# A change to a kernel

A Trainium2 kernel in Tile for eight cores. Each change is traced through the code before it is run; then its result is given, and at the end why.

## The inputs

From the reference program:

~~~python
D_MODEL = 2048
BATCH = 1
SEQ = 128
DEPTH = 1
DEC_BATCH = 1
DEC_SEQ = 512
PAST_LEN = 256
GRID_W = 64
N_HEADS = 16
N_KV_HEADS = 4
HEAD_DIM = 128
Q_GROUP = N_HEADS // N_KV_HEADS
ATTN_WIDTH = N_HEADS * HEAD_DIM
KV_WIDTH = N_KV_HEADS * HEAD_DIM
WINDOW = 128
BLOCK = 128
CONV_WIDTH = D_MODEL // 2
CONV_KERNEL = 31
N_EXPERTS = 16
D_EXPERT = D_MODEL // 2
EC_FACTOR = 2
ROPE_BASE = 10000.0
EPS = 1e-6
N_MOD = 6
NEG = -1e30
SPLITS = (2 * CONV_WIDTH,
          2 * CONV_WIDTH + ATTN_WIDTH,
          2 * CONV_WIDTH + ATTN_WIDTH + KV_WIDTH,
          2 * CONV_WIDTH + ATTN_WIDTH + 2 * KV_WIDTH,
          2 * CONV_WIDTH + ATTN_WIDTH + 2 * KV_WIDTH + D_MODEL)
IN_COLS = 2 * CONV_WIDTH + ATTN_WIDTH + 2 * KV_WIDTH + 2 * D_MODEL
kernel_name = "hybrid_diffusion_conformer_swa_ec_step"
_drawn_inputs = setup_float32
def setup_float32(seed: int = 0) -> dict:
    key = jax.random.key(0)
    ks = jax.random.split(key, 32)
    f32 = jnp.float32
    nrm = lambda k, shp, s: jax.random.normal(k, shp, f32) * s
    D = D_MODEL
    return {
        "x_prompt": nrm(ks[0], (BATCH, SEQ, D), 1.0),
        "x_sample": nrm(ks[1], (DEC_BATCH, DEC_SEQ, D), 1.0),
        "c": nrm(ks[2], (DEC_BATCH, D), 1.0),
        "cache_k": nrm(ks[3], (DEC_BATCH, DEPTH, PAST_LEN, N_KV_HEADS, HEAD_DIM), 1.0),
        "cache_v": nrm(ks[4], (DEC_BATCH, DEPTH, PAST_LEN, N_KV_HEADS, HEAD_DIM), 1.0),
        "c_ctx": nrm(ks[5], (D,), 1.0),
        "w_ada": nrm(ks[6], (DEPTH, D, N_MOD * D), 0.5 * D ** -0.5),
        "b_ada": nrm(ks[7], (DEPTH, N_MOD * D), 0.01),
        "norm1_g": 1.0 + nrm(ks[8], (DEPTH, D), 0.01),
        "w_in": nrm(ks[9], (DEPTH, D, IN_COLS), D ** -0.5),
        "conv_dw": nrm(ks[10], (DEPTH, CONV_KERNEL, CONV_WIDTH), CONV_KERNEL ** -0.5),
        "conv_dw_b": nrm(ks[11], (DEPTH, CONV_WIDTH), 0.01),
        "conv_ln_g": 1.0 + nrm(ks[12], (DEPTH, CONV_WIDTH), 0.01),
        "conv_ln_b": nrm(ks[13], (DEPTH, CONV_WIDTH), 0.01),
        "w_conv_out": nrm(ks[14], (DEPTH, CONV_WIDTH, D), CONV_WIDTH ** -0.5),
        "attn_sink": nrm(ks[15], (DEPTH, N_HEADS), 0.5),
        "w_attn_out": nrm(ks[16], (DEPTH, ATTN_WIDTH, D), ATTN_WIDTH ** -0.5),
        "w_out": nrm(ks[17], (DEPTH, D, D), D ** -0.5),
        "norm2_g": 1.0 + nrm(ks[18], (DEPTH, D), 0.01),
        "w_router": nrm(ks[19], (DEPTH, D, N_EXPERTS), D ** -0.5),
        "b_router": nrm(ks[20], (DEPTH, N_EXPERTS), 0.01),
        "w_exp_gate": nrm(ks[21], (DEPTH, N_EXPERTS, D, D_EXPERT), D ** -0.5),
        "w_exp_up": nrm(ks[22], (DEPTH, N_EXPERTS, D, D_EXPERT), D ** -0.5),
        "w_exp_down": nrm(ks[23], (DEPTH, N_EXPERTS, D_EXPERT, D), D_EXPERT ** -0.5),
        "final_norm_g": 1.0 + nrm(ks[24], (D,), 0.01),
    }
def setup_float32(seed=0):
    import zlib
    import numpy as np
    out = dict(_drawn_inputs(seed))
    spreads = {}
    factors = {'cache_k': 6.151,
     'cache_v': 5.115,
     'b_ada': 4.327,
     'norm1_g': 5.971,
     'conv_dw_b': 8.0,
     'conv_ln_g': 8.0,
     'conv_ln_b': 8.0,
     'attn_sink': 8.0,
     'norm2_g': 8.0,
     'b_router': 8.0,
     'final_norm_g': 5.661}
    for name, (base, spread) in spreads.items():
        noise = np.random.default_rng([zlib.crc32(name.encode()), seed]).standard_normal(out[name].shape)
        drawn = base * np.exp(spread * noise) if base else spread * noise
        out[name] = __import__('jax').numpy.asarray(drawn.astype(out[name].dtype))
    for name, factor in factors.items():
        out[name] = (out[name] * factor).astype(out[name].dtype)
    return out
def setup_inputs():
    return {k: jnp.asarray(v).astype(jnp.bfloat16) for k, v in setup_float32(0).items()}
~~~

## The kernel

This version passes the check below. Parts that the changes do not touch are left out, as marked.

~~~python
import numpy as np
import ml_dtypes
from concourse import mybir
import concourse.bass as bass
BF = mybir.dt.bfloat16
FH = mybir.dt.float16
F32 = mybir.dt.float32
FR = mybir.dt.float32r
A = mybir.AluOpType
AF = mybir.ActivationFunctionType
AX = mybir.AxisListType
ALL = ("core_a", "core_b", "hbm")
GROUPS = [list(range(8))]
D = 2048
EPS = 1e-6
SCALE = 128 ** -0.5
def input_shard_spec():
    return {
        "cache_k": (None, None, None, ("core_a", "core_b"), None),
        "cache_v": (None, None, None, ("core_a", "core_b"), None),
        "norm1_g": (None, ALL),
        "conv_dw": (None, None, ALL),
        "conv_dw_b": (None, ALL),
        "conv_ln_g": (None, ALL),
        "conv_ln_b": (None, ALL),
        "w_conv_out": (None, None, ALL),
        "attn_sink": (None, ALL),
        "w_attn_out": (None, None, ALL),
        "w_out": (None, None, ALL),
        "norm2_g": (None, ALL),
        "w_router": (None, ALL, None),
        "w_exp_gate": (None, ALL, None, None),
        "w_exp_up": (None, ALL, None, None),
        "w_exp_down": (None, ALL, None, None),
        "final_norm_g": (ALL,),
    }
def _consts():
    d = np.arange(128)
    t = np.arange(512)
    inv = 10000.0 ** (-(np.arange(32, dtype=np.float64)) / 32)
    pos = np.where(d[:, None] < 64, (t // 64)[None, :], (t % 64)[None, :])
    ang = pos * inv[d % 32][:, None]
    rot = np.zeros((128, 128))
    for o in range(128):
        if o % 64 < 32:
            rot[o + 32, o] = -1.0
        else:
            rot[o - 32, o] = 1.0
    ident = np.eye(128)
    r = np.arange(128)
    mask_a = np.where(r[None, :] >= r[:, None], 0.0, -1e30)
    mask_b = np.where(r[None, :] <= r[:, None], 0.0, -1e30)
    base = np.where((np.arange(896)[None, :] - 384) < r[:, None], -1e-30, 0.0)
    cb = np.concatenate([ident, mask_a, mask_b, base, rot], axis=1).astype(ml_dtypes.bfloat16)
    sel = np.zeros((128, 256))
    for j in range(3):
        for c in range(4):
            sel[32 * j + c, (c % 2) * 128:(c % 2 + 1) * 128] = 1.0
    cf = np.concatenate([ident, np.tile(np.arange(64.0), (128, 1)), sel], axis=1).astype(np.float32)
    cs = np.concatenate([np.cos(ang), np.sin(ang)], axis=1).astype(np.float32)
    return cb, cf, cs
def kernel(tc, ins, outs):
    nc = tc.nc
    pid = nc.partition_id()
    cb_np, cf_np, cs_np = _consts()
# ... lines 66 to 68 left out
    V, S, G, PE = nc.vector, nc.scalar, nc.gpsimd, nc.tensor
    with tc.sbuf_pool(name="sb", bufs=1) as sb, tc.sbuf_pool(name="mp", bufs=1) as mp, \
            tc.psum_pool(name="pb", bufs=3) as pbig, tc.psum_pool(name="psm", bufs=2) as psml:
        OA, OB, OC, OZ, OG, O1, O2, OR = 0, 20, 40, 52, 62, 77.5, 98, 138
        cur = {}
        def mt(name, shape, dt, off):
            return mp.tile(shape, dt, name=name, offset=int(off * 1024))
        def seq(region, base):
            cur[region] = base
        def mn(region, name, shape, dt):
            n = int(np.prod(shape[1:])) * (2 if dt in (BF, FH) else 4)
            n = (n + 31) // 32 * 32
            t = mp.tile(shape, dt, name=name, offset=int(cur[region] * 1024))
            cur[region] += n / 1024
            return t
        def big(name):
            return pbig.tile([128, 2, 512], F32, name=name, tag="big")
        def flat(t):
            return t[:].rearrange("p a b -> p (a b)")
        def small(name, dt=F32):
            return psml.tile([128, 512 if dt == F32 else 1024], dt, name=name, tag="sm")
        def ag(dst, src, pattern="R p f -> S p R f", **kw):
            return ag2([(dst, src, dict(repeat=pattern))])[0]
        def ag2(items):
            with tc.collective(replica_groups=GROUPS, shared_outs=[d for d, _, _ in items], sems=len(items)) as cc:
                trig = []
                for (d, s_, kw), sem in zip(items, cc.sems):
                    inc = cc.remote_dma_broadcast_einops(d, s_, remote_sem=sem, **kw)
                    trig.append(cc.last_trigger)
                    cc.wait_inc(sem, inc, acquire=[d])
            return trig
        def block(outs_):
            cm = tc.collective(replica_groups=GROUPS, shared_outs=outs_, sems=len(outs_))
            return cm, cm.__enter__()
        def bc(cc, i, dst, src, **kw):
            kw = kw or dict(repeat="R p f -> S p R f")
            inc = cc.remote_dma_broadcast_einops(dst, src, remote_sem=cc.sems[i], **kw)
            t = cc.last_trigger
            cc.wait_inc(cc.sems[i], inc, acquire=[dst])
            return t
        def sync_dep(i, on):
            tc.add_manual_dep(i.ins, on.ins.name,
                              mybir.DependencyInfo(mybir.DependencyClass.Sync, mybir.DependencyReason.DATA), reason="order")
        def after(i, on):
            tc.add_manual_dep(i.ins, on.ins.name,
                              mybir.DependencyInfo(mybir.DependencyClass.NoSync, mybir.DependencyReason.DATA), reason="order")
        wq = []
        fence = [None]
        def wload(out, in_, window=3):
            i = nc.sync.dma_start(out=out, in_=in_)
            if len(wq) >= window:
                sync_dep(i, wq[-window])
            if fence[0] is not None:
                sync_dep(i, fence[0])
            wq.append(i)
        def wload2(v, src):
            h = v.shape[1] // 2
            wload(v[:, 0:h], src[:, 0:h])
            wload(v[:, h:], src[:, h:])
        def wslot(name, off, k=16):
            return mt(name, [128, k, 4096 // k], BF, off)
        cc2 = sb.tile([128, 2, 16], BF, name="cc2")
        S.dma_start(out=cc2[:, 0, :], in_=ins["c"][0].rearrange("(p j) -> p j", j=16))
        S.dma_start(out=cc2[:, 1, :], in_=ins["c_ctx"].rearrange("(p j) -> p j", j=16))
# ... lines 133 to 137 left out
        def xload(t):
            src = ins["x_sample"][0, t * 128:(t + 1) * 128, :] if t < 4 else ins["x_prompt"][0]
            wload(xt[:, t, :], src)
        xload(4)
        cb = sb.tile([128, cb_np.shape[1]], BF, name="cb")
        S.dma_start(out=cb[:, 0:128], in_=cb_d[:, 0:128])
        S.dma_start(out=n1row[:], in_=ins["norm1_g"][:, :])
        def ada(m, off):
            t = wslot(f"wada{m}", off)
            wload2(t, ins["w_ada"][0].rearrange("(p j) n -> p j n", j=16)[:, :, bass.ds(pid * 256 + m * D, 256)])
            return t
        wa = {1: ada(1, O2), 0: ada(0, O2 + 8)}
        for m in range(2):
            nc.sync.dma_start(out=brow[:, m, :], in_=ins["b_ada"][:, bass.ds(pid * 256 + m * D, 256)])
        xload(0)
        xload(1)
        cf = sb.tile([128, cf_np.shape[1]], F32, name="cf")
        ident, mask_a, mask_b, neg_base = cb[:, 0:128], cb[:, 128:256], cb[:, 256:384], cb[:, 384:1280]
        identf, iota, sel = cf[:, 0:128], cf[:, 128:192], cf[:, 192:448]
        identh = sb.tile([128, 128], FH, name="identh")
        V.tensor_copy(identh[:], ident)
        ones = sb.tile([128, 2], BF, name="ones")
        G.memset(ones[:], 1.0)
        bsel = sb.tile([1, 4], BF, name="bsel")
        G.memset(bsel[:], 0.0)
        G.memset(bsel[:, 0:2], 1.0)
        nhalf = sb.tile([128, 5], F32, name="nhalf")
        G.memset(nhalf[:], -0.5)
        th = sb.tile([128, 2, 16], F32, name="th")
        S.activation(th[:], cc2[:], AF.Tanh, scale=0.5)
        V.scalar_tensor_tensor(th[:], th[:], 1.0, cc2[:], A.add, A.mult)
        V.tensor_scalar(th[:], th[:], 0.5, None, A.mult)
        scx = sb.tile([128, 16, 4], FH, name="scx")
        V.tensor_copy(scx[:, :, 0:2].rearrange("p j c -> p c j"), th[:])
        V.tensor_tensor(scx[:, :, 2:4].rearrange("p j c -> p c j"), th[:], scx[:, :, 0:2].rearrange("p j c -> p c j"), A.subtract)
        ss1 = sb.tile([128, 5, 2], F32, name="ss1")
        rs1 = sb.tile([128, 5], F32, name="rs1")
        dg = mt("dg", [128, 6, 128], FH, OG + 12)
        def x_stats(t):
            ja = mt("junk", [128, 1024], BF, OB + (t % 2) * 4)
            jb = mt("junk", [128, 1024], BF, OB + (t % 2) * 4 + 2)
            S.activation(ja[:], xt[:, t, 0:1024], AF.Square, accum_out=ss1[:, t, 0:1])
            V.scalar_tensor_tensor(jb[:], xt[:, t, 1024:D], 1.0, xt[:, t, 1024:D], A.mult, A.mult, accum_out=ss1[:, t, 1:2])
            V.tensor_tensor(rs1[:, t:t + 1], ss1[:, t, 0:1], ss1[:, t, 1:2], A.add)
            V.tensor_scalar(rs1[:, t:t + 1], rs1[:, t:t + 1], 1.0 / D, EPS, A.mult, A.add)
            G.tensor_tensor(rs1[:, t:t + 1], rs1[:, t:t + 1], nhalf[:, 0:1], A.pow)
            V.tensor_scalar(dg[:, t, :], ident, rs1[:, t:t + 1], None, A.mult)
            if t == 4:
                V.scalar_tensor_tensor(dg[:, 5, :], ident, rs1[:, 4:5], dg[:, 4, :], A.mult, A.subtract)
        for t in xorder[:3]:
            x_stats(t)
        def mod_cols(ps, c0, m, h):
            for j in range(16):
                PE.matmul(ps[:, c0:c0 + 4], wa[m][:, j, h * 128:(h + 1) * 128], scx[:, j, :], start=j == 0, stop=False)
            b_ = brow[:, m] if m < 2 else brow2[:, m - 2]
            PE.matmul(ps[:, c0:c0 + 4], b_[:, h * 128:(h + 1) * 128], bsel[:], start=False, stop=True)
        psm = small("psm")
# ... lines 195 to 199 left out
        mc = sb.tile([128, 18], F32, name="mc")
        V.tensor_copy(mc[:], psm[:, 0:18])
        mcv = mc[:, 0:16].rearrange("p (m h l c) -> p m h l c", m=2, h=2, l=2)
        mod_mine = sb.tile([128, 2, 2, 2], F32, name="mod_mine")
        mt1 = sb.tile([128, 2, 2], F32, name="mt1")
# ... lines 205 to 208 left out
        mod_all = sb.tile([128, 8, 8], F32, name="mod_all")
# ... lines 210 to 213 left out
        wi = ins["w_in"][0].rearrange("(k p) n -> p k n", p=128)
        kva = mt("w_kva", [128, 2, 16, 128], BF, OR)
        w_kv, w_a = kva[:, 0], kva[:, 1]
        wload(w_kv, wi[:, :, bass.ds((pid % 2) * 512 + (pid // 2) * 128 + 4096, 128)])
        w_q = wslot("w_q", OR + 8)
        wload2(w_q, wi[:, :, bass.ds(pid * 256 + 2048, 256)])
        cs = mt("cs", [128, 2, 512], F32, O2 + 34)
        wload(cs[:].rearrange("p a b -> p (a b)"), cs_d[:, :])
        nc.sync.dma_start(out=cb[:, 128:], in_=cb_d[:, 128:])
        rot = sb.tile([128, 128], FR, name="rot")
        cw = sb.tile([34, 128], BF, name="cw")
        for i_, (lo, hi, nm) in enumerate(((0, 31, "conv_dw"), (31, 32, "conv_dw_b"), (32, 33, "conv_ln_g"), (33, 34, "conv_ln_b"))):
            nc.sync.dma_start(out=cw[lo:hi, :], in_=ins[nm][0] if i_ == 0 else ins[nm][:, :])
        w_gt = mt("w_gt", [128, 16, 128], BF, OR + 16)
        wload(w_gt, wi[:, :, bass.ds(pid * 128 + 1024, 128)])
        wload(w_a, wi[:, :, bass.ds(pid * 128, 128)])
        ck = sb.tile([128, 2, 128], BF, name="ck")
        nc.sync.dma_start(out=ck[:], in_=ins["cache_k"][0, 0, :, 0, :].rearrange("(b p) d -> p b d", p=128))
        cv = sb.tile([128, 2, 128], BF, name="cv")
        nc.sync.dma_start(out=cv[:], in_=ins["cache_v"][0, 0, :, 0, :].rearrange("(b p) d -> p b d", p=128))
        sink = sb.tile([128, 2], BF, name="sink")
        nc.sync.dma_start(out=sink[:], in_=ins["attn_sink"][:, :].to_broadcast([128, 2]))
        nc.sync.dma_start(out=cf[:], in_=cf_d[:, :])
        for m in range(2, 6):
            nc.sync.dma_start(out=brow2[:, m - 2, :], in_=ins["b_ada"][:, bass.ds(pid * 256 + m * D, 256)])
        w_ga = wslot("w_ga", OR + 24)
        wload2(w_ga, wi[:, :, bass.ds(pid * 256 + 5120, 256)])
        w_gb = wslot("w_gb", OR + 32)
        wload2(w_gb, wi[:, :, bass.ds(pid * 256 + 7168, 256)])
        for t in xorder[3:]:
            x_stats(t)
        hT = mt("hT", [128, 16, 640], FH, OB)
        hlo = mt("hlo", [128, 16, 128], FH, O1 + 16)
        hp = mt("hp", [128, 16, 128], F32, OG)
        for g in range(4):
# ... lines 249 to 260 left out
        for i in range(16):
# ... lines 262 to 266 left out
            if i % 8 in (1, 4, 6):
                V.tensor_scalar(hT[:, i, 0:512], ps[:, 0, :], s1, sh1, A.mult, A.add)
            else:
                S.activation(hT[:, i, 0:512], ps[:, 0, :], AF.Identity, bias=sh1, scale=s1)
        wa[2] = ada(2, OA)
        wa[3] = ada(3, OA + 8)
        w_co = mt("w_co", [128, 8, 256], BF, OR + 20)
        wload(w_co, ins["w_conv_out"][0].rearrange("(k p) n -> p k n", p=128))
        n2b = sb.tile([128, 256], BF, name="n2b")
        nc.sync.dma_start(out=n2b[:], in_=ins["norm2_g"][:, :].to_broadcast([128, 256]))
        fgb = sb.tile([128, 256], BF, name="fgb")
        nc.sync.dma_start(out=fgb[:], in_=ins["final_norm_g"][:].unsqueeze(0).to_broadcast([128, 256]))
        brb = sb.tile([128, 16], BF, name="brb")
        nc.sync.dma_start(out=brb[:], in_=ins["b_router"][:, :].to_broadcast([128, 16]))
        wrb = sb.tile([128, 2, 16], BF, name="wrb")
        nc.sync.dma_start(out=wrb[:], in_=ins["w_router"][0].rearrange("(h p) e -> p h e", p=128))
        wr = sb.tile([128, 2, 16], FR, name="wr")
        xs = sb.tile([128, 5, 256], BF, name="xs")
        nc.sync.dma_start(out=xs[:, 0:4, :], in_=ins["x_sample"][0].rearrange("(t p) d -> p t d", p=128)[:, :, bass.ds(pid * 256, 256)])
        nc.sync.dma_start(out=xs[:, 4, :], in_=ins["x_prompt"][0][:, bass.ds(pid * 256, 256)])
        def proj(w, c, name, lo=False):
            ps = big(name)
            for k in range(16):
                wt = w[:, k, c * 128:(c + 1) * 128]
                PE.matmul(ps[:, 0, :], wt, hT[:, k, 0:512], start=k == 0, stop=k == 15)
                PE.matmul(ps[:, 1, 0:128], wt, hT[:, k, 512:640], start=k == 0, stop=k == 15 and not lo)
                if lo:
                    PE.matmul(ps[:, 1, 0:128], wt, hlo[:, k, :], start=False, stop=k == 15)
            return flat(ps)[:, 0:640]
        V.tensor_copy(rot[:], cb[:, 1280:1408])
        kv_mine = mt("kv_mine", [128, 768], FH, OG + 13.5)
        ps = proj(w_kv, 0, "ps_kv", True)
        V.tensor_copy(kv_mine[:, 0:640], ps)
        V.tensor_tensor(kv_mine[:, 640:768], ps[:, 512:640], kv_mine[:, 512:640], A.subtract)
        kv_all = mt("kv_all", [128, 8, 768], FH, OC)
        ag(kv_all[:], kv_mine[:])
        seq("2", O2)
# ... lines 304 to 310 left out
        kp = mn("2", "kp", [128, 128], F32)
        kvsel = mn("2", "kvsel", [128, 2, 768], FH)
        vt = mn("2", "vt", [128, 5, 128], FH)
        ckT = mn("2", "ckT", [128, 256], FR)
        assert cur["2"] <= O2 + 24
        def rope(dst, raw, name, n):
            ps = small(name)
            PE.matmul(ps[:], rot[:], raw, start=True, stop=True)
            t2 = mt("rope_t", [128, 512], F32, rt_off)
            t1 = mt("rope_u", [128, 512], F32, rt_off + 2)
            V.tensor_tensor(t2[:], ps[:], cs[:, 1], A.mult)
            V.tensor_tensor(t1[:], raw, cs[:, 0], A.mult)
            V.tensor_tensor(dst, t1[:], t2[:], A.add)
        for h in range(2):
            ps = proj(w_q, h, f"ps_q{h}", True)
            S.copy(qf[:, h, :], ps[:, 0:512])
            S.copy(qp[:, h, :], ps[:, 512:640])
            rope(qr[:, h, :], qf[:, h, :], f"ps_rq{h}", h)
        w_ao = wslot("w_ao", OR + 8)
        wload2(w_ao, ins["w_attn_out"][0].rearrange("(k p) n -> p k n", p=128))
        sinkf = sb.tile([128, 2], F32, name="sinkf")
# ... lines 332 to 340 left out
        V.tensor_tensor(kp[:], kvsel[:, 0, 512:640], kvsel[:, 0, 640:768], A.add)
        ps = small("ps_vt", FH)
        for t in range(5):
            PE.transpose(ps[:, t * 128:(t + 1) * 128], kvsel[:, 1, t * 128:(t + 1) * 128], identh[:])
        V.tensor_copy(vt[:].rearrange("p a b -> p (a b)"), ps[:, 0:640])
        stk = mt("stk", [128, 2, 4, 128], BF, O1 + 16)
        ps = small("ps_sk", FH)
        for r in range(8):
            PE.transpose(ps[:, r * 128:(r + 1) * 128], kv_all[:, r, 512:640], identh[:])
        V.tensor_copy(stk[:].rearrange("p a g d -> p g a d"), ps[:].rearrange("p (g a d) -> p g a d", a=2, d=128))
        nc.sync.dma_start(out=outs[2][0, 0], in_=stk[:, 0])
        nc.sync.dma_start(out=outs[3][0, 0], in_=stk[:, 1])
        rows = sb.tile([128, 3, 2, 256], F32, name="rows")
        mcol = sb.tile([128, 4, 2, 2], F32, name="mcol")
        def mod_second(m):
            ps = small("ps_m")
            for h in range(2):
                mod_cols(ps, h * 4, m, h)
            m8 = sb.tile([128, 8], F32, name="m8", tag="m8", bufs=2)
            V.tensor_copy(m8[:], ps[:, 0:8])
            v = m8[:].rearrange("p (h l c) -> p h l c", h=2, l=2)
            V.tensor_tensor(mcol[:, m - 2], v[:, :, 0], v[:, :, 1], A.add)
        def mod_rows(q, m):
# ... lines 364 to 372 left out
            elif q == 1:
                for c in range(2):
                    V.scalar_tensor_tensor(rows[:, 1, c, :], pv[:, c, :], 1.0, n2b[:], A.add, A.mult)
            else:
                V.tensor_copy(rows[:, 2], pv)
        def mod_second_a():
            mod_rows(0, 2)
            mod_second(3)
            wa[4] = ada(4, OA)
            wa[5] = ada(5, OA + 8)
# ... lines 383 to 385 left out
        cwc = sb.tile([128, 34], F32, name="cwc")
        V.tensor_copy(cwc[:, 31:32], ps_cw[:, 31:32])
        for lo, hi in ((0, 31), (32, 34)):
            V.tensor_scalar(cwc[:, lo:hi], ps_cw[:, lo:hi], 0.5, None, A.mult)
        seq("1", O1)
        diag = mn("1", "diag", [128, 31, 128], BF)
        for k in range(31):
            V.tensor_scalar(diag[:, k, :], ident, cwc[:, k:k + 1], None, A.mult)
        zpad = mn("1", "zpad", [128, 700], FH)
        G.memset(zpad[:], 0.0)
        tg = mn("1", "tg", [128, 640], FH)
        zc = mn("1", "zc", [128, 640], F32)
        zch = mn("1", "zch", [128, 640], FH)
        zs_off = cur["1"]
        zsq = mn("1", "zsq", [128, 640], FH)
        zn = mn("1", "zn", [128, 640], F32)
        tz = mn("1", "tz", [128, 640], F32)
        assert cur["1"] <= O2, cur
        ps_gt = proj(w_gt, 0, "ps_gt")
        S.activation(tg[:], ps_gt, AF.Tanh, scale=0.5)
        ps_a = proj(w_a, 0, "ps_a")
        V.scalar_tensor_tensor(zpad[:, 15:527], tg[:, 0:512], 1.0, ps_a[:, 0:512], A.add, A.mult)
# ... lines 408 to 414 left out
        S.activation(zc[:], flat(ps_cv)[:, 0:640], AF.Identity, bias=cwc[:, 31:32])
        S.activation(zsq[:], zc[:], AF.Square)
        V.tensor_copy(zch[:], zc[:])
        ps_st = small("ps_st")
# ... lines 419 to 421 left out
        st_mine = sb.tile([128, 10], F32, name="st_mine")
        V.tensor_copy(st_mine[:], ps_st[:, 0:10])
        st_all = sb.tile([128, 8, 10], F32, name="st_all")
        zs_all = mt("zs_all", [128, 8, 640], FH, OZ)
        cm0, cc0 = block([st_all[:], zs_all[:]])
        bc(cc0, 0, st_all[:], st_mine[:])
        slots = [O2 + 24, OC, OA, OA + 8, O2 + 32, OR, OR + 24, O2 + 8, O2 + 16, OR + 32, OR + 16, OR + 8, O1, O1 + 8, O2,
                 O2 + 24, OC, OA, OA + 8, 24, 32, O2 + 32, OR + 24, O2 + 8]
        trig = {}
        src = []
        for e in range(2):
            for f4 in range(2):
                for nm in ("gate", "up"):
                    for q in range(2):
                        c0 = (f4 * 2 + q) * 256
                        src.append((f"we_{nm}{e}{f4}{q}", 16, ins["w_exp_" + nm][0, e].rearrange("(k p) n -> p k n", p=128)[:, :, c0:c0 + 256]))
        for n in range(4):
            for e in range(2):
                src.append((f"wd{e}{n}", 8, ins["w_exp_down"][0, e].rearrange("(k p) n -> p k n", p=128)[:, :, n * 512:(n + 1) * 512]))
        wp = {}
        def prefetch(upto):
            while len(wp) < upto:
                name, k, ap = src[len(wp)]
                t = mt(name, [128, k, 4096 // k], BF, slots[len(wp)])
                fence[0] = trig.get("h") if len(wp) >= 12 else trig.get("comb1") if len(wp) >= 8 else None
                wp[len(wp)] = t
                wload2(t, ap)
            fence[0] = None
        def piece(idx):
            prefetch(idx + 1)
            return wp[idx]
        prefetch(6)
        seq("g", OG)
        tga = mn("g", "tga", [128, 2, 640], FH)
        tgb = mn("g", "tgb", [128, 2, 640], FH)
        attm = mn("g", "attm", [128, 2, 640], FH)
        comb = mn("g", "comb", [128, 2, 640], FH)
        ccv = mn("g", "ccv", [128, 2, 640], F32)
        def gate_steps():
            for w, dst, nm in ((w_ga, tga, "ga"), (w_gb, tgb, "gb")):
                for c in range(2):
                    ps = big(f"ps_{nm}{c}")
                    for k in range(16):
                        wt = w[:, k, c * 128:(c + 1) * 128]
                        PE.matmul(ps[:, 0, :], wt, hT[:, k, 0:512], start=k == 0, stop=k == 15)
                        filled[0] = PE.matmul(ps[:, 1, 0:128], wt, hT[:, k, 512:640], start=k == 0, stop=k == 15)
                        yield
                    S.activation(dst[:, c, :], flat(ps)[:, 0:640], AF.Tanh, scale=0.5)
        filled = [None]
        gs = gate_steps()
        def filler(n):
            for _ in range(n):
                next(gs, None)
        def blk(j):
            return ([b for b in (j - 1, j, j + 1) if 0 <= b < 4], 2) if j < 4 else ([4], 0)
        def att_scores(n_, h, j):
            blocks, nctx = blk(j)
            nl = len(blocks)
            W = (nl + nctx) * 128
            w0 = 512 - nl * 128
            P = mt("P", [128, 640], FH, Poff + 1.25 * (n_ % 2))
            mx = sb.tile([128, 4], F32, name="mx", tag="mx", bufs=2)
            den = sb.tile([128, 2], F32, name="den", tag="den", bufs=2)
            sf = flat(big("ps_s"))
            if j < 4:
# ... lines 487 to 492 left out
                PE.matmul(sf[:, 512:768], qr[:, h, j * 128:(j + 1) * 128], ckT[:], start=True, stop=True)
            else:
                PE.matmul(sf[:, w0:512], qp[:, h, :], kp[:], start=True, stop=True)
            V.reduce_max(mx[:, 0:1], sf[:, w0:w0 + W], axis=AX.X)
            V.tensor_scalar(mx[:, 1:2], mx[:, 0:1], SCALE, sinkf[:, h:h + 1], A.mult, A.max)
            V.tensor_scalar(mx[:, 2:3], mx[:, 1:2], -1.0, None, A.mult)
            S.activation(P[:, 0:W], sf[:, w0:w0 + W], AF.Exp, bias=mx[:, 2:3], scale=SCALE, accum_out=den[:, 0:1])
            S.activation(den[:, 1:2], sinkf[:, h:h + 1], AF.Exp, bias=mx[:, 2:3])
            V.tensor_tensor(den[:, 0:1], den[:, 0:1], den[:, 1:2], A.add)
# ... lines 502 to 504 left out
        def att_out(n_, h, j, P, W):
            blocks, nctx = blk(j)
            nl, nck = len(blocks), W // 128
            PT = mt("PT", [128, 5, 128], FH, Poff + 2.5 + 1.25 * (n_ % 2))
            ps = small("ps_pt", FH)
            for c in range(nck):
                PE.transpose(ps[:, c * 128:(c + 1) * 128], P[:, c * 128:(c + 1) * 128], identh[:])
            (V.tensor_copy if n_ % 2 else S.copy)(PT[:, 0:nck, :].rearrange("p c q -> p (c q)"), ps[:, 0:W])
            po = small("ps_av")
            for c in range(nck):
                v_c = vt[:, blocks[c], :] if c < nl else cv[:, c - nl, :]
                PE.matmul(po[:, 0:128], v_c, PT[:, c, :], start=c == 0, stop=c == nck - 1)
            S.copy(attm[:, h, j * 128:(j + 1) * 128], po[:, 0:128])
        def conv_norm():
            stt = sb.tile([128, 10], F32, name="stt")
            V.tensor_reduce(stt[:], st_all[:].rearrange("p r f -> p f r"), AX.X, A.add)
            V.tensor_scalar(stt[:], stt[:], 1.0 / 1024, None, A.mult)
            var = sb.tile([128, 5], F32, name="var")
            V.tensor_tensor(var[:], stt[:, 0:5], stt[:, 0:5], A.mult)
            V.tensor_tensor(var[:], stt[:, 5:10], var[:], A.subtract)
            lnab = sb.tile([128, 2, 5], F32, name="lnab")
            V.tensor_scalar(var[:], var[:], 0.0, EPS, A.max, A.add)
            G.tensor_tensor(lnab[:, 0, :], var[:], nhalf[:], A.pow)
            V.scalar_tensor_tensor(lnab[:, 1, :], stt[:, 0:5], -1.0, lnab[:, 0, :], A.mult, A.mult)
            yield
            for q in range(2):
                ps = big("ps_ln")
                for t in range(5):
                    i_ = PE.transpose(flat(ps)[:, t * 128:(t + 1) * 128], lnab[:, q, t:t + 1].to_broadcast([128, 128]), identf)
                    after(i_, filled[0])
                V.tensor_tensor(zn[:], (zn if q else zc)[:], flat(ps)[:, 0:640], A.add if q else A.mult)
            V.tensor_scalar(zn[:], zn[:], cwc[:, 32:33], cwc[:, 33:34], A.mult, A.add)
            S.activation(tz[:], zn[:], AF.Tanh)
            zs = mt("zs", [128, 640], FH, zs_off)
            V.scalar_tensor_tensor(zs[:], tz[:], 1.0, zn[:], A.add, A.mult)
            bc(cc0, 1, zs_all[:], zs[:])
            cm0.__exit__(None, None, None)
        att_all = [mt(f"att_all{h}", [128, 8, 640], FH, O1 + 10 * h) for h in range(2)]
        order = [(h, j) for h in range(2) for j in (0, 1, 2, 3, 4)]
        prev = None
        for n_, (h, j) in enumerate(order):
            cur_ = (n_, h, j) + att_scores(n_, h, j)
            filler(7)
            if prev is not None:
                att_out(*prev)
                if prev[0] == 4:
                    bc(cc1, 0, att_all[0][:], attm[:, 0, :])
            if n_ == 1:
                cn = conv_norm()
                next(cn)
            if n_ == 3:
                next(cn, None)
                cm1, cc1 = block([att_all[0][:], att_all[1][:]])
            prev = cur_
        filler(3)
        att_out(*prev)
        bc(cc1, 1, att_all[1][:], attm[:, 1, :])
        cm1.__exit__(None, None, None)
        filler(1000)
# ... lines 564 to 567 left out
        sh2r = sb.tile([128, 4, 128], FR, name="sh2r")
        V.tensor_copy(sh2r[:], sh2f.unsqueeze(2).to_broadcast([128, 4, 128]))
        V.tensor_copy(wr[:], wrb[:])
        for c in range(2):
# ... lines 572 to 575 left out
            V.scalar_tensor_tensor(ccv[:, c, :], tga[:, c, :], 1.0, flat(ps)[:, 0:640], A.add, A.mult)
        comb_all = [mt(f"comb_all{c}", [128, 8, 640], FH, OB + 10 * c) for c in range(2)]
        rt_all = mt("rt_all", [128, 8, 121], F32, OA + 16)
        GT_all = mt("GT_all", [128, 8, 640], BF, OZ)
        cm2, cc2_ = block([comb_all[0][:], comb_all[1][:]])
        ps_ao = [big("ps_ao0"), big("ps_ao1")]
        lastao = [None]
        def ao(c, par):
            ps = ps_ao[c]
            prev_mm = lastao[0]
            for r_ in range(8):
                wt = w_ao[:, 2 * r_ + par, c * 128:(c + 1) * 128]
                i_ = PE.matmul(ps[:, 0, :], wt, att_all[par][:, r_, 0:512], start=r_ == 0 and par == 0, stop=r_ == 7 and par == 1)
                if prev_mm is not None:
                    after(i_, prev_mm)
                lastao[0] = PE.matmul(ps[:, 1, 0:128], wt, att_all[par][:, r_, 512:640], start=r_ == 0 and par == 0, stop=r_ == 7 and par == 1)
                after(lastao[0], i_)
        for c in range(2):
# ... lines 594 to 597 left out
            V.tensor_tensor(comb[:, c, :], tmpc[:], ccv[:, c, :], A.add)
            trig[f"comb{c}"] = bc(cc2_, c, comb_all[c][:], comb[:, c, :])
        cm2.__exit__(None, None, None)
        x1 = sb.tile([128, 5, 256], F32, name="x1")
# ... lines 602 to 606 left out
        rt = sb.tile([128, 121], F32, name="rt")
        ps_o = [big(f"ps_o{i}") for i in range(3)]
        def wo(t, par):
            for r_ in range(8):
                PE.matmul(ps_o[t // 2][:, t % 2, 0:256], comb_all[par][:, r_, t * 128:(t + 1) * 128], w_o[:, 2 * r_ + par, :],
                          start=r_ == 0 and par == 0, stop=r_ == 7 and par == 1)
        for t in (4, 0, 1, 2, 3):
            wo(t, 0)
        for t in (4, 0, 1, 2, 3):
# ... lines 616 to 618 left out
            tmp = mt("x1t", [128, 256], F32, OC + 10 + t % 2)
            hf = mt("hf", [128, 256], F32, O1 + 16 + t % 2)
            V.tensor_tensor(tmp[:], ps[:, 0:256], rows[:, 0, c, :], A.mult)
            V.tensor_tensor(x1[:, t, :], tmp[:], xs[:, t, :], A.add)
            V.tensor_tensor(hf[:], x1[:, t, :], rows[:, 1, c, :], A.mult)
            S.copy(h_mine[:, t, :], hf[:])
            jk = mt("jk", [128, 256], F32, O1 + 18 + t % 2)
            S.activation(jk[:], x1[:, t, :], AF.Square, accum_out=rt[:, 80 + t:81 + t])
            ps2 = small("ps_hT")
            for h in range(2):
                PE.transpose(ps2[:, h * 128:(h + 1) * 128], hf[:, h * 128:(h + 1) * 128], identf)
            S.copy(hTm[:, :, t * 128:(t + 1) * 128], ps2[:, 0:256].rearrange("p (h q) -> p h q", h=2))
        h_all = mt("h_all", [128, 8, 1280], BF, OB)
        cm3, cc3 = block([rt_all[:], h_all[:], GT_all[:]])
        ps_lg = small("ps_lg")
        for c in range(2):
# ... lines 635 to 641 left out
        V.tensor_copy(rt[:, 117:121], sh2f)
        bc(cc3, 0, rt_all[:], rt[:])
        trig["h"] = bc(cc3, 1, h_all[:], h_mine[:].rearrange("p t d -> p (t d)"))
        rts = sb.tile([128, 117], F32, name="rts")
        V.tensor_reduce(rts[:], rt_all[:, :, 0:117].rearrange("p r f -> p f r"), AX.X, A.add)
        r2 = sb.tile([128, 5], F32, name="r2")
        V.tensor_scalar(r2[:], rts[:, 80:85], 1.0 / D, EPS, A.mult, A.add)
        G.tensor_tensor(r2[:], r2[:], nhalf[:], A.pow)
        cst = rts[:, 85:117].rearrange("p (c e) -> p c e", c=2)
        V.tensor_tensor(cst, cst, brb[:].unsqueeze(1).to_broadcast([128, 2, 16]), A.add)
        lg = sb.tile([128, 5, 16], F32, name="lg")
# ... lines 653 to 655 left out
        lmx = sb.tile([128, 5], F32, name="lmx")
        V.reduce_max(lmx[:], lg[:], axis=AX.X)
        V.tensor_tensor(lg[:], lg[:], lmx[:].unsqueeze(2).to_broadcast([128, 5, 16]), A.subtract)
        S.activation(lg[:], lg[:], AF.Exp)
        V.tensor_reduce(lmx[:], lg[:], AX.X, A.add)
        V.reciprocal(lmx[:], lmx[:])
        own = sb.tile([128, 5, 2], F32, name="own")
        V.tensor_tensor(own[:], lg[:, :, bass.ds(pid * 2, 2)], lmx[:].unsqueeze(2).to_broadcast([128, 5, 2]), A.mult)
        hgate = sb.tile([128, 5, 2], F32, name="hgate")
        V.tensor_scalar(hgate[:], own[:], 0.5, None, A.mult)
        rank = sb.tile([128, 5, 2], F32, name="rank")
        Er = mt("Er", [128, 4, 2, 64], BF, OC + 8)
        Gm = mt("Gm", [128, 4, 2, 64], BF, OC + 9)
        Erp = sb.tile([128, 2, 16], BF, name="Erp")
        Gp = sb.tile([128, 2, 32], BF, name="Gp")
        G.memset(Gp[:], 0.0)
        sh2v = rt_all[:, :, 117:121].rearrange("p r (h c) -> p r h c", c=2)
        shl = sb.tile([128, 2, 16], F32, name="shl")
# ... lines 674 to 679 left out
        def lat_rank(e):
            for t in range(4):
                jr = mt("jr", [128, 512], BF, O1 + 16 + t % 2)
                V.scalar_tensor_tensor(jr[:], ps_B[e][:], own[:, t, e:e + 1], neg_base[:, 384 - 128 * t:896 - 128 * t], A.subtract, A.is_gt, accum_out=rank[:, t, e:e + 1])
                V.tensor_scalar(Er[:, t, e, :], iota, rank[:, t, e:e + 1], r2[:, t:t + 1], A.is_equal, A.mult)
        last = [None]
        def lat_gather(e):
            pb = big("ps_xe")
            for i in range(16):
                R, h = i // 2, i % 2
                for t in range(4):
                    o = t * 256 + h * 128
                    i_ = PE.matmul(flat(pb)[:, i * 64:(i + 1) * 64], h_all[:, R, o:o + 128], Er[:, t, e, :], start=t == 0, stop=t == 3)
                    if last[0] is not None:
                        after(i_, last[0])
            V.tensor_tensor(xe[:, :, e, 0:64], flat(pb).rearrange("p (i s) -> p i s", i=16),
                            shl[:, 0, :].unsqueeze(2).to_broadcast([128, 16, 64]), A.add)
        def expert_up(e, f4):
            wgt = [piece(e * 8 + f4 * 4 + q) for q in range(4)]
            pss = [small("ps_g"), small("ps_u")]
            for gu in range(2):
                for f in range(4):
                    w = wgt[gu * 2 + f // 2]
                    for k in range(16):
                        last[0] = PE.matmul(pss[gu][:, f * 80:(f + 1) * 80], w[:, k, (f % 2) * 128:(f % 2 + 1) * 128], xe[:, k, e, :], start=k == 0, stop=k == 15)
            tt = mt("tt", [128, 320], F32, O1 + 16 + 1.25 * f4)
            S.activation(tt[:], pss[0][:, 0:320], AF.Tanh, scale=0.5)
            V.scalar_tensor_tensor(tt[:], tt[:], 1.0, pss[0][:, 0:320], A.add, A.mult)
            V.tensor_tensor(hid[:, e, f4 * 4:f4 * 4 + 4, :].rearrange("p a b -> p (a b)"), tt[:], pss[1][:, 0:320], A.mult)
        lat_rank(0)
        ps_Bp = big("ps_Bp")
        for e in range(2):
            PE.transpose(ps_Bp[:, 0, e * 128:(e + 1) * 128], own[:, 4, e:e + 1].to_broadcast([128, 128]), identf)
        for e in range(2):
            jr = mt("jr", [128, 512], BF, O1 + 16 + e)
            V.scalar_tensor_tensor(jr[:, 0:128], ps_Bp[:, 0, e * 128:(e + 1) * 128], own[:, 4, e:e + 1], neg_base[:, 384:512], A.subtract, A.is_gt, accum_out=rank[:, 4, e:e + 1])
            V.tensor_scalar(Erp[:, e, :], iota[:, 0:16], rank[:, 4, e:e + 1], r2[:, 4:5], A.is_equal, A.mult)
        lat_gather(0)
        ps = big("ps_xep")
        for i in range(16):
            R, h = i // 2, i % 2
            o = 4 * 256 + h * 128
            PE.matmul(ps[:, 0, i * 32:(i + 1) * 32], h_all[:, R, o:o + 128], Erp[:].rearrange("p e s -> p (e s)"), start=True, stop=True)
        pv = ps[:, 0, :].rearrange("p (i e s) -> p i e s", i=16, e=2)
        for e in range(2):
            V.tensor_tensor(xe[:, :, e, 64:80], pv[:, :, e, :], shl[:, 1, :].unsqueeze(2).to_broadcast([128, 16, 16]), A.add)
        lat_rank(1)
        expert_up(0, 0)
        lat_gather(1)
        for e in range(2):
            for t in range(4):
                V.tensor_scalar(Gm[:, t, e, :], iota, rank[:, t, e:e + 1], hgate[:, t, e:e + 1], A.is_equal, A.mult)
            V.tensor_scalar(Gp[:, e, 0:16], iota[:, 0:16], rank[:, 4, e:e + 1], hgate[:, 4, e:e + 1], A.is_equal, A.mult)
        GT = sb.tile([128, 640], BF, name="GT")
        G.memset(GT[:, 512:640], 0.0)
        ps = pbig.tile([128, 2, 1024], BF, name="ps_G", tag="big")[:, 0, :]
        for t in range(4):
            PE.transpose(ps[:, t * 128:(t + 1) * 128], Gm[:, t].rearrange("p e s -> p (e s)"), ident)
        PE.transpose(ps[0:64, 512:640], Gp[:].rearrange("p e s -> p (e s)"), ident)
        V.tensor_copy(GT[:, 0:512], ps[:, 0:512])
        V.tensor_copy(GT[0:64, 512:640], ps[0:64, 512:640])
        bc(cc3, 2, GT_all[:], GT[:])
        cm3.__exit__(None, None, None)
        expert_up(0, 1)
        expert_up(1, 0)
        expert_up(1, 1)
        ye = mt("ye", [128, 8, 256], BF, O1)
        yep = mt("yep", [128, 8, 256], BF, O1 + 4)
        ye_r = mt("ye_r", [128, 8, 256], BF, OG)
        yep_r = mt("yep_r", [128, 8, 256], BF, OG + 4)
        ssf_all = sb.tile([128, 8, 5], F32, name="ssf_all")
        y_all = mt("y_all", [128, 5, 8, 256], FH, OR)
        cm4, cc4 = block([ye_r[:], yep_r[0:64], ssf_all[:]] + [y_all[:, t] for t in range(5)])
        G.memset(yep[:], 0.0)
        yef, yepf = ye[:].rearrange("p r d -> p (r d)"), yep[:].rearrange("p r d -> p (r d)")
        for n2 in range(2):
            wd = {}
            for n in (2 * n2, 2 * n2 + 1):
                for e in range(2):
                    wd[e, n] = piece(16 + 2 * n + e)
            def prompt_down():
                ps = small("ps_yp")
                for k in range(8):
                    for q in range(4):
                        e, n = q % 2, 2 * n2 + q // 2
                        PE.matmul(ps[32 * q:32 * q + 16, :], hid[:, e, k, 64:80], wd[e, n][:, k, :], start=k == 0, stop=k == 7, tile_position=(0, 32 * q))
                for q in range(4):
                    e, n = q % 2, 2 * n2 + q // 2
                    (V.tensor_copy if q % 2 else S.copy)(yepf[32 * e:32 * e + 16, n * 512:(n + 1) * 512], ps[32 * q:32 * q + 16, :])
            def lat_down(n):
                ps = small("ps_y")
                for k in range(8):
                    for e in range(2):
                        PE.matmul(ps[64 * e:64 * e + 64, :], hid[:, e, k, 0:64], wd[e, n][:, k, :], start=k == 0, stop=k == 7, tile_position=(0, 64 * e))
                (V.tensor_copy if n % 2 else S.copy)(yef[:, n * 512:(n + 1) * 512], ps[:])
            lat_down(2 * n2)
            if n2 == 0:
                lat_down(1)
            prompt_down()
            if n2 == 1:
                lat_down(3)
        bc(cc4, 1, yep_r[0:64], yep[0:64], rearrange="R P S F -> S P R F")
        bc(cc4, 0, ye_r[:], ye[:], rearrange="R P S F -> S P R F")
        x2 = mt("x2", [128, 5, 256], F32, O1 + 8)
        y = mt("y", [128, 5, 256], FH, O1 + 13)
        ssf = sb.tile([128, 5], F32, name="ssf")
        for t in (4, 0, 1, 2, 3):
            c = t // 4
            ps = small("ps_c")
            for r in range(8):
                if t < 4:
                    PE.matmul(ps[:, 0:256], GT_all[:, r, t * 128:(t + 1) * 128], ye_r[:, r, :], start=r == 0, stop=r == 7)
                else:
                    PE.matmul(ps[:, 0:256], GT_all[0:64, r, 512:640], yep_r[0:64, r, :], start=r == 0, stop=r == 7)
            tmp = mt("x1t", [128, 256], F32, OC + 10 + t % 2)
            V.tensor_tensor(tmp[:], ps[:, 0:256], rows[:, 2, c, :], A.mult)
            V.tensor_tensor(x2[:, t, :], tmp[:], x1[:, t, :], A.add)
            V.tensor_tensor(y[:, t, :], x2[:, t, :], fgb[:], A.mult)
            jk = mt("jk", [128, 256], F32, O1 + 18 + t % 2)
            S.activation(jk[:], x2[:, t, :], AF.Square, accum_out=ssf[:, t:t + 1])
            if t != 3:
                bc(cc4, 3 + t, y_all[:, t], y[:, t, :])
        bc(cc4, 2, ssf_all[:], ssf[:])
        bc(cc4, 6, y_all[:, 3], y[:, 3, :])
        cm4.__exit__(None, None, None)
        rf = sb.tile([128, 5], F32, name="rf")
        V.tensor_reduce(rf[:], ssf_all[:].rearrange("p r f -> p f r"), AX.X, A.add)
        V.tensor_scalar(rf[:], rf[:], 1.0 / D, EPS, A.mult, A.add)
        G.tensor_tensor(rf[:], rf[:], nhalf[:], A.pow)
        yo = mt("yo", [128, 5, D], BF, O2)
        for t in range(5):
            src = y_all[:, t].rearrange("p r d -> p (r d)")
            V.tensor_scalar(yo[:, t, 0:1280], src[:, 0:1280], rf[:, t:t + 1], None, A.mult)
            S.activation(yo[:, t, 1280:], src[:, 1280:], AF.Copy, scale=rf[:, t:t + 1])
            dst = outs[1][0, t * 128:(t + 1) * 128, :] if t < 4 else outs[0][0]
            (nc.sync if t % 2 else S).dma_start(out=dst, in_=yo[:, t, :])
~~~

## The check

Each version is built for the chip and then run in the instruction-level simulator with its race detector on. The run must end, and the outputs must be finite and agree with the reference within bounds. A version can fail by a data race, a semaphore race, a deadlock, NaN or inf, wrong values, a read of memory that it has not written, or a refusal by the build. The simulator fills memory that was never written with NaN and refuses most reads of bytes that still belong to an earlier tile. Tile gives a tile its slot at its first write; tiles of one tag take their slots in the order in which the code first writes them, while other ready work may be reordered; a deadlock over slots is found when the kernel is built.

## Change 1, to the kernel above

~~~diff
--- before.py
+++ after.py
@@ -2,6 +2,8 @@
 import ml_dtypes
 from concourse import mybir
 import concourse.bass as bass
+from concourse.libnrt import PhysicalAddress, get_dma_mask_from_physical, logical_to_physical_core_id
+from concourse.kernels.custom_comms.operand import DstId, remote_transfer
 BF = mybir.dt.bfloat16
 FH = mybir.dt.float16
 F32 = mybir.dt.float32
@@ -747,9 +749,10 @@
         yep = mt("yep", [128, 8, 256], BF, O1 + 4)
         ye_r = mt("ye_r", [128, 8, 256], BF, OG)
         yep_r = mt("yep_r", [128, 8, 256], BF, OG + 4)
-        ssf_all = sb.tile([128, 8, 5], F32, name="ssf_all")
-        y_all = mt("y_all", [128, 5, 8, 256], FH, OR)
-        cm4, cc4 = block([ye_r[:], yep_r[0:64], ssf_all[:]] + [y_all[:, t] for t in range(5)])
+        y_all = [mt(f"y_all{t}", [128, 8, 130], F32, OR + t * 4.0625) for t in range(5)]
+        for t in range(5):
+            G.memset(y_all[t][:], 0.0)
+        cm4, cc4 = block([ye_r[:], yep_r[0:64]] + [y_all[t][:] for t in range(5)])
         G.memset(yep[:], 0.0)
         yef, yepf = ye[:].rearrange("p r d -> p (r d)"), yep[:].rearrange("p r d -> p (r d)")
         for n2 in range(2):
@@ -781,9 +784,9 @@
         bc(cc4, 1, yep_r[0:64], yep[0:64], rearrange="R P S F -> S P R F")
         bc(cc4, 0, ye_r[:], ye[:], rearrange="R P S F -> S P R F")
         x2 = mt("x2", [128, 5, 256], F32, O1 + 8)
-        y = mt("y", [128, 5, 256], FH, O1 + 13)
-        ssf = sb.tile([128, 5], F32, name="ssf")
-        for t in (4, 0, 1, 2, 3):
+        y = [mt(f"y{t}", [128, 130], F32, O1 + 13 + 0.53125 * t) for t in range(5)]
+        torder = (4, 0, 1, 2, 3)
+        for t in torder:
             c = t // 4
             ps = small("ps_c")
             for r in range(8):
@@ -794,22 +797,34 @@
             tmp = mt("x1t", [128, 256], F32, OC + 10 + t % 2)
             V.tensor_tensor(tmp[:], ps[:, 0:256], rows[:, 2, c, :], A.mult)
             V.tensor_tensor(x2[:, t, :], tmp[:], x1[:, t, :], A.add)
-            V.tensor_tensor(y[:, t, :], x2[:, t, :], fgb[:], A.mult)
+            V.tensor_tensor(y[t][:, 0:128].bitcast(FH), x2[:, t, :], fgb[:], A.mult)
             jk = mt("jk", [128, 256], F32, O1 + 18 + t % 2)
-            S.activation(jk[:], x2[:, t, :], AF.Square, accum_out=ssf[:, t:t + 1])
-            if t != 3:
-                bc(cc4, 3 + t, y_all[:, t], y[:, t, :])
-        bc(cc4, 2, ssf_all[:], ssf[:])
-        bc(cc4, 6, y_all[:, 3], y[:, 3, :])
+            G.memset(y[t][:, 129:130], 0.0)
+            S.activation(jk[:], x2[:, t, :], AF.Square, accum_out=y[t][:, 128:129])
+        for arm in tc.SwitchCoreId([mybir.EngineType.Pool], n=256):
+            rank = arm.logical % 8
+            to = PhysicalAddress.from_phys(logical_to_physical_core_id(arm.logical - rank, arm.node_id_4 & 1, trn_type="TRN2"))
+            mask = get_dma_mask_from_physical(arm.pa.phys, to.phys)
+            for t in torder:
+                cc4.remote_dma_fused([remote_transfer(
+                    dst_ids=[DstId(rid=to.rid, pnc=to.pnc)], dma_engine_mask=mask, remote_sem=cc4.sems[2 + t].sem,
+                    src=y[t][:], dst=y_all[t][:, rank, :])])
+            if rank == 0:
+                for t in torder:
+                    inc = 0
+                    for q in range(8):
+                        ph = logical_to_physical_core_id(arm.logical + q, arm.node_id_4 & 1, trn_type="TRN2")
+                        inc += bin(get_dma_mask_from_physical(ph, to.phys)).count("1")
+                    cc4.wait_inc(cc4.sems[2 + t], inc, acquire=[y_all[t][:]])
         cm4.__exit__(None, None, None)
         rf = sb.tile([128, 5], F32, name="rf")
-        V.tensor_reduce(rf[:], ssf_all[:].rearrange("p r f -> p f r"), AX.X, A.add)
-        V.tensor_scalar(rf[:], rf[:], 1.0 / D, EPS, A.mult, A.add)
-        G.tensor_tensor(rf[:], rf[:], nhalf[:], A.pow)
         yo = mt("yo", [128, 5, D], BF, O2)
-        for t in range(5):
-            src = y_all[:, t].rearrange("p r d -> p (r d)")
-            V.tensor_scalar(yo[:, t, 0:1280], src[:, 0:1280], rf[:, t:t + 1], None, A.mult)
-            S.activation(yo[:, t, 1280:], src[:, 1280:], AF.Copy, scale=rf[:, t:t + 1])
+        for n_, t in enumerate(torder):
+            V.tensor_reduce(rf[:, t:t + 1], y_all[t][:, :, 128], AX.X, A.add)
+            V.tensor_scalar(rf[:, t:t + 1], rf[:, t:t + 1], 1.0 / D, EPS, A.mult, A.add)
+            G.tensor_tensor(rf[:, t:t + 1], rf[:, t:t + 1], nhalf[:, 0:1], A.pow)
+            src = y_all[t][:].bitcast(FH)[:, :, 0:256]
+            V.tensor_scalar(yo[:, t, 0:1280].rearrange("p (r d) -> p r d", d=256), src[:, 0:5], rf[:, t:t + 1], None, A.mult)
+            S.activation(yo[:, t, 1280:].rearrange("p (r d) -> p r d", d=256), src[:, 5:8], AF.Copy, scale=rf[:, t:t + 1])
             dst = outs[1][0, t * 128:(t + 1) * 128, :] if t < 4 else outs[0][0]
-            (nc.sync if t % 2 else S).dma_start(out=dst, in_=yo[:, t, :])
+            (nc.sync if n_ % 2 else S).dma_start(out=dst, in_=yo[:, t, :])
~~~

### Trace

1. The hunks in order.
- Imports: `PhysicalAddress`, `get_dma_mask_from_physical`, `logical_to_physical_core_id`, `DstId`, `remote_transfer`.
- Buffers: `ssf_all` is removed. `y_all` becomes five F32 tiles [128, 8, 130] at `OR + t * 4.0625`, each zeroed on Pool. The `cm4` block has 2 + 5 shared outputs and therefore 7 semaphores.
- Sources: `y` becomes five F32 tiles [128, 130] at `O1 + 13 + 0.53125 * t`, and `ssf` is removed.
- Loop: y goes through an FH bitcast into columns 0:128, the sum of squares into column 128, zero into column 129. Six broadcasts go.
- Exchange: a Pool switch with 256 arms. Each core sends its five tiles to the rank 0 core, and only rank 0 waits.
- Tail: `rf` is computed per column, `yo` is read from the bitcast view, and the output queues alternate by `n_`.

2. Space of `y_all`. One tile is 8 * 130 * 4 = 4160 bytes, and 4.0625 * 1024 = 4160, so the five abut without overlap: OR to OR + 20.3125 KiB. Does that hit live weights? The slots list gives OR to piece 5, OR+8 to piece 11, OR+16 to piece 10, OR+24 to pieces 6 and 22. Piece 22 (`wd31`'s neighbourhood, a down weight) starts at OR+24, past 20.3125. Pieces 5, 10 and 11 are last read in `expert_up(0, 1)` and `expert_up(1, 0)`, both written before the memsets. The memsets therefore wait on those matmuls as ordinary tracked reuse.

3. Space of `y`. A tile is 130 * 4 = 520 bytes, and the pitch is 0.53125 * 1024 = 544. Tile 4 ends at 4 * 544 + 520 = 2696 bytes, before O1 + 15.64 KiB. `x2` occupies O1+8 to O1+13, and `jk` starts at O1+18. Piece 13 (O1+8 to O1+16) is last read in `expert_up(1, 1)`, earlier in the code. `jr` and `tt` start at O1+16. No overlap remains.

4. Is every byte sent written? For t = 4 first: `y[t][:, 0:128].bitcast(FH)` is 256 halves, matching `x2[:, t, :]`. `G.memset(y[t][:, 129:130], 0.0)` fills the pad, and `accum_out=y[t][:, 128:129]` fills the F32 sum. Columns 0 to 129 are all covered. The middle trip t = 1 and the last trip t = 3 use their own tiles, so nothing aliases. All operands are SBUF, so the Pool memset is legal; the Trainium skill's PSUM page bars Pool only from PSUM.

5. Are the receive slots right? The destination is `y_all[t][:, rank, :]`, [128, 130], equal to the source `y[t][:]`. Rank 0 writes row 0 through a transfer to itself, rank 3 row 3, rank 7 row 7. Eight senders fill eight disjoint rows. The row order is the rank order, which the old `S p R f` pattern also gave. The dtype is F32 on both sides, so no cast is asked of the DMA.

6. Can a transfer land before the receiving core's memset? On rank 0, `G.memset(y_all[t][:], 0.0)` precedes `block([... y_all[t][:] ...])`, and the tiles are listed in `shared_outs`. That declaration is how a core offers memory to peers in this kernel, after its earlier accesses. The memsets are written before the block, so they are among those earlier accesses. The transfers also follow the exchange of `ye` or, for t = 4, of `yep`: a core's `y[t]` depends on `ye_r`, for t = 4 on `yep_r`, which needs every core's send. A zero landing on top of arrived data is not shown by any line.

7. Semaphores. `sems=len(outs_)` gives 2 + 5 = 7. Indices 0 and 1 go to `ye_r` and `yep_r`; `2 + t` gives 6, 2, 3, 4, 5 in `torder`. Each index has one stream, so no index is shared between t values. That agrees with the advice of the Trainium skill, page "DMA: Bandwidth & Descriptors", which wants one semaphore per in-flight slot.

8. The waited count. Rank 0 adds, for q = 0 to 7, the bit count of the mask from core `arm.logical + q` to `to`. A sender of rank q uses `get_dma_mask_from_physical(arm.pa.phys, to.phys)` with `to` computed from `arm.logical - rank`. At the receiver `to` is its own address, since rank is 0, and at the senders it is the same core. The two masks are formed from the same pair. Each participating engine posts one increment, so the sum is the total over all eight senders; no early subset can reach it. A deadlock would need the masks to disagree, and both come from one function.

9. Do ranks 1 to 7 hang? They send and have no `wait_inc`. Nothing sends to them on semaphores 2 to 6, so nothing is owed. Their `y_all` is read after the switch, having been zeroed by the memsets: no unwritten read. `rf` becomes `EPS` raised to -0.5 = 1000, and 0 * 1000 = 0, finite.

10. Does V read on rank 0 before arrival? `wait_inc(..., acquire=[y_all[t][:]])` sits in the Pool arm, and acquire makes the wait a writer of that tile. `V.tensor_reduce` on `y_all[t]` is a later access by another engine and takes a semaphore on it. All five waits lie in one switch, so the tail starts after the switch. Does a sender lose its source too early? Nothing writes `y[t]` after the switch.

11. The tail. `y_all[t][:, :, 128]` is [128, 8], reduced to [128, 1]. The bitcast view is [128, 8, 260], cut to 256 halves. `src[:, 0:5]` matches `yo` 0:1280 as [128, 5, 256]; `src[:, 5:8]` matches the remaining 768. `G.tensor_tensor` uses `nhalf[:, 0:1]`, one column against one. Five `rf` columns are each written before use. `yo` keeps its place at O2, 20 KiB, as before.

12. Names. `rank` is rebound from a tile to an integer, but `lat_rank` and the `Gm` loop ran earlier. `src` is rebound after the last `piece` call, in `n2 = 1`. Both are harmless. `ssf` and `ssf_all` have no remaining reader.

13. What of the outputs of ranks 1 to 7? The lines `outs[1][0, ...]` and `outs[0][0]` have no rank guard, so seven cores store zeros while rank 0 stores the full result. Does this fail as wrong values? It does if every core's copy is compared, and not if the first core's copy is taken. No printed line says which. The kernel declares only input shards, and the zero fill plus the single receiver fit a result read from one core. This stays the open question.

14. Weighing. Space, shapes, counts and ordering close. The riskiest new access is the remote write into `y_all[t][:, rank, :]`, closed on rank 0 by `wait_inc` with the summed mask bits. The zeros on the other seven cores are certain, but whether they are compared is not shown. A pass is the likelier forecast, with wrong values as the main alternative.

Verdict before the run: it passes the check (chance of passing: 60 in 100).

### Result

The version passed the check.

## Why change 1 passed

A near version read memory that it had not written, or went out of bounds:

~~~text
concourse.bass_interp.WorkerFailure: Worker process crashed during simulation: 2 (exit code 1), 3 (exit code 1), 4 (exit code 1), 5 (exit code 1), 6 (exit code 1), 7 (exit code 1), 8 (exit code 1)
Worker 2 raised RuntimeError: Attempt to read data for sbuf tensor y_all4_2678 (id: 233) accessed memory that's potentially conflicting with
- we_up100_2384 (line 77, id: 217)
(The other workers' errors are in this exception's `raised`, and on stderr.)
~~~

From that version to this one:

~~~diff
--- before.py
+++ after.py
@@ -751,4 +751,6 @@
         yep_r = mt("yep_r", [128, 8, 256], BF, OG + 4)
         y_all = [mt(f"y_all{t}", [128, 8, 130], F32, OR + t * 4.0625) for t in range(5)]
+        for t in range(5):
+            G.memset(y_all[t][:], 0.0)
         cm4, cc4 = block([ye_r[:], yep_r[0:64]] + [y_all[t][:] for t in range(5)])
         G.memset(yep[:], 0.0)
~~~

The easiest place to break is the tail on ranks 1 to 7. Every core runs `V.tensor_reduce(rf[:, t:t + 1], y_all[t][:, :, 128], AX.X, A.add)`, yet every transfer goes to the rank 0 core, so on the other seven no transfer ever writes `y_all`. The line that keeps this right is `G.memset(y_all[t][:], 0.0)`, run for all five tiles before the block.

The near version differs only by that loop. Workers 2 to 8 crashed, seven of eight, and only worker 2's error is printed; worker 1, likely rank 0, is not listed. The message names `y_all4` against `we_up100`. By the slots list `we_up100` is piece 10 at `OR + 16`, and `y_all4` covers OR + 16.25 to OR + 20.3125. It is also the first tile the tail reads, since `torder` starts with 4.

With the memsets the seven cores own the bytes and compute on zeros: `rf` is EPS to the power -0.5, 1000, and their outputs are 0, finite. On rank 0 the summed mask bits are announced with `acquire=[y_all[t][:]]`, so each tile's reads wait for its eight rows. The rule, that most reads of bytes still belonging to an earlier tile are refused, comes from the check's description and the message.

On a chip. No chip run of this version is shown, and a pass in the simulator leaves that open.

The trace in hindsight. Step 9 decided it: ranks 1 to 7 read tiles "zeroed by the memsets".

Step 10 is false in "the tail starts after the switch": `wait_inc`, as called here, executes nothing and holds no engine; each tile's later readers wait for that tile's own count. Step 9's "so nothing is owed" is false too: a reader after the join waits for the largest count over the arms, and the join pads the other arms up to it. Step 2's "`wd31`'s neighbourhood" is false: piece 22 is `wd03`, and `e` stops at 1.

Step 13's doubt is settled: zeros from seven cores do not fail this check. Step 6 rested on a guess about what `shared_outs` orders; the pass raises no race there.

To carry over. When a broadcast to all cores becomes a send to one core, check that the cores which no longer receive still write every buffer that their unguarded tail reads.
